# Start-up load order, K rotary partner rows by DMA, layer-1 norm sums in split fp32r, and the ordering of the final stores

A Trainium2 kernel in Tile, reviewed for correctness before it was run.

## The reference

~~~python
import jax, jax.numpy as jnp
from jax import lax
import numpy as np
D_MODEL = 1024
BATCH = 1
SEQ = 512
DEPTH = 2
DEC_BATCH = 8
DEC_SEQ = 1
PAST_LEN = 2048
PAGE_SIZE = 128
CONV_WIDTH = D_MODEL
CONV_KERNEL = 31
CONV_BUF = CONV_KERNEL - 1
N_HEADS = 16
HEAD_DIM = 64
N_KV_HEADS = 2
GROUP = N_HEADS // N_KV_HEADS
ATTN_WIDTH = N_HEADS * HEAD_DIM
KV_WIDTH = N_KV_HEADS * HEAD_DIM
WINDOW = 128
BLOCK = 128
ROPE_DIM = HEAD_DIM // 4
ROPE_THETA = 500000.0
EPS = 1e-6
NEG = -1e30
IN_SIZES = (2 * CONV_WIDTH, CONV_WIDTH, ATTN_WIDTH, KV_WIDTH, KV_WIDTH, ATTN_WIDTH, D_MODEL, D_MODEL)
IN_COLS = sum(IN_SIZES)
kernel_name = "hybrid_conformer_swa_sink_gated_step"
def rms_norm(x, g):
    xf = x.astype(jnp.float32)
    y = xf * lax.rsqrt(jnp.mean(xf * xf, axis=-1, keepdims=True) + EPS)
    return (y * g.astype(jnp.float32)).astype(x.dtype)
def layer_norm(x, g, b):
    xf = x.astype(jnp.float32)
    mu = jnp.mean(xf, axis=-1, keepdims=True)
    var = jnp.mean(jnp.square(xf - mu), axis=-1, keepdims=True)
    y = (xf - mu) * lax.rsqrt(var + EPS)
    return (y * g.astype(jnp.float32) + b.astype(jnp.float32)).astype(x.dtype)
def partial_rope(x, pos):
    half = ROPE_DIM // 2
    inv = ROPE_THETA ** (-jnp.arange(0, ROPE_DIM, 2, dtype=jnp.float32) / ROPE_DIM)
    ang = pos.astype(jnp.float32)[:, None] * inv[None, :]
    cos = jnp.cos(ang)[None, :, None, :]
    sin = jnp.sin(ang)[None, :, None, :]
    xf = x.astype(jnp.float32)
    x1, x2, rest = xf[..., :half], xf[..., half:ROPE_DIM], xf[..., ROPE_DIM:]
    out = jnp.concatenate([x1 * cos - x2 * sin, x2 * cos + x1 * sin, rest], axis=-1)
    return out.astype(x.dtype)
def split_in(z):
    idx = np.cumsum(np.array(IN_SIZES))[:-1].tolist()
    return jnp.split(z, idx, axis=-1)
def sink_attention(q, k, v, mask, sinks):
    s = jnp.einsum('nbqkgd,nbskd->nbkgqs', q.astype(jnp.float32), k.astype(jnp.float32))
    s = s * (HEAD_DIM ** -0.5)
    s = jnp.where(mask[None, :, None, None], s, NEG)
    sk = sinks.astype(jnp.float32).reshape(1, 1, N_KV_HEADS, GROUP, 1, 1)
    m = jnp.maximum(jnp.max(s, axis=-1, keepdims=True), sk)
    p = jnp.exp(s - m)
    denom = jnp.sum(p, axis=-1, keepdims=True) + jnp.exp(sk - m)
    o = jnp.einsum('nbkgqs,nbskd->nbqkgd', p / denom, v.astype(jnp.float32))
    return o.astype(q.dtype)
def attend_prompt(q, k, v, sinks):
    n, t = q.shape[0], q.shape[1]
    nb = t // BLOCK
    qb = q.reshape(n, nb, BLOCK, N_KV_HEADS, GROUP, HEAD_DIM)
    kb = k.reshape(n, nb, BLOCK, N_KV_HEADS, HEAD_DIM)
    vb = v.reshape(n, nb, BLOCK, N_KV_HEADS, HEAD_DIM)
    zero = jnp.zeros_like(kb[:, :1])
    kk = jnp.concatenate([jnp.concatenate([zero, kb[:, :-1]], axis=1), kb], axis=2)
    vv = jnp.concatenate([jnp.concatenate([zero, vb[:, :-1]], axis=1), vb], axis=2)
    i = jnp.arange(BLOCK)[None, :, None]
    j = jnp.arange(2 * BLOCK)[None, None, :]
    blk = jnp.arange(nb)[:, None, None]
    diff = BLOCK + i - j
    kpos = (blk - 1) * BLOCK + j
    mask = (diff >= 0) & (diff < WINDOW) & (kpos >= 0)
    o = sink_attention(qb, kk, vv, mask, sinks)
    return o.reshape(n, t, ATTN_WIDTH), k[:, -WINDOW:], v[:, -WINDOW:]
def make_attend_sample(k_buf, v_buf):
    def attend_sample(q, k, v, sinks):
        n, t = q.shape[0], q.shape[1]
        kk = jnp.concatenate([k_buf, k], axis=1)
        vv = jnp.concatenate([v_buf, v], axis=1)
        qpos = PAST_LEN + jnp.arange(t)
        kpos = jnp.concatenate([PAST_LEN - WINDOW + jnp.arange(WINDOW), qpos])
        diff = qpos[:, None] - kpos[None, :]
        mask = ((diff >= 0) & (diff < WINDOW))[None]
        qb = q.reshape(n, 1, t, N_KV_HEADS, GROUP, HEAD_DIM)
        o = sink_attention(qb, kk[:, None], vv[:, None], mask, sinks)
        return o.reshape(n, t, ATTN_WIDTH), kk[:, -WINDOW:], vv[:, -WINDOW:]
    return attend_sample
def hybrid_layer(x, pos, conv_buf, attend, norm_g, w_in, conv_w, conv_b, ln_g, ln_b,
                 w_conv_out, sinks, w_attn_out, w_out):
    n, t, _ = x.shape
    h = rms_norm(x, norm_g)
    z = jnp.einsum('ntd,dc->ntc', h, w_in)
    glu, gate_a, q, k, v, gate_b, mg_a, mg_b = split_in(z)
    u = glu[..., :CONV_WIDTH] * jax.nn.sigmoid(glu[..., CONV_WIDTH:])
    full = jnp.concatenate([conv_buf, u], axis=1)
    c = lax.conv_general_dilated(full, conv_w[:, None, :], window_strides=(1,), padding='VALID',
                                 dimension_numbers=('NWC', 'WIO', 'NWC'),
                                 feature_group_count=CONV_WIDTH) + conv_b
    c = jax.nn.silu(layer_norm(c, ln_g, ln_b)) * jax.nn.silu(gate_a)
    y_a = jnp.einsum('ntc,cd->ntd', c, w_conv_out)
    new_conv = full[:, -CONV_BUF:]
    q = partial_rope(q.reshape(n, t, N_HEADS, HEAD_DIM), pos)
    k = partial_rope(k.reshape(n, t, N_KV_HEADS, HEAD_DIM), pos)
    v = v.reshape(n, t, N_KV_HEADS, HEAD_DIM)
    o, new_k, new_v = attend(q, k, v, sinks)
    y_b = jnp.einsum('nte,ed->ntd', o * jax.nn.silu(gate_b), w_attn_out)
    y = jax.nn.sigmoid(mg_a) * y_a + jax.nn.sigmoid(mg_b) * y_b
    return x + jnp.einsum('ntd,de->nte', y, w_out), new_conv, new_k, new_v
def setup_inputs(seed: int = 0) -> dict:
    key = jax.random.key(seed)
    ks = jax.random.split(key, 17)
    f = jnp.float32
    nrm = lambda k, shape, s: jax.random.normal(k, shape, f) * s
    return {
        "x_prompt": nrm(ks[0], (BATCH, SEQ, D_MODEL), 1.0),
        "x_sample": nrm(ks[1], (DEC_BATCH, DEC_SEQ, D_MODEL), 1.0),
        "state_conv": nrm(ks[2], (DEPTH, DEC_BATCH, CONV_BUF, CONV_WIDTH), 0.5),
        "cache_k_win": nrm(ks[3], (DEPTH, DEC_BATCH, WINDOW, N_KV_HEADS, HEAD_DIM), 1.0),
        "cache_v_win": nrm(ks[4], (DEPTH, DEC_BATCH, WINDOW, N_KV_HEADS, HEAD_DIM), 1.0),
        "norm_g": 1.0 + nrm(ks[5], (DEPTH, D_MODEL), 0.1),
        "w_in": nrm(ks[6], (DEPTH, D_MODEL, IN_COLS), D_MODEL ** -0.5),
        "conv_w": nrm(ks[7], (DEPTH, CONV_KERNEL, CONV_WIDTH), CONV_KERNEL ** -0.5),
        "conv_b": nrm(ks[8], (DEPTH, CONV_WIDTH), 0.02),
        "conv_ln_g": 1.0 + nrm(ks[9], (DEPTH, CONV_WIDTH), 0.1),
        "conv_ln_b": nrm(ks[10], (DEPTH, CONV_WIDTH), 0.02),
        "w_conv_out": nrm(ks[11], (DEPTH, CONV_WIDTH, D_MODEL), CONV_WIDTH ** -0.5),
        "attn_sinks": nrm(ks[12], (DEPTH, N_HEADS), 0.5),
        "w_attn_out": nrm(ks[13], (DEPTH, ATTN_WIDTH, D_MODEL), ATTN_WIDTH ** -0.5),
        "w_out": nrm(ks[14], (DEPTH, D_MODEL, D_MODEL), D_MODEL ** -0.5),
        "final_norm_g": 1.0 + nrm(ks[15], (D_MODEL,), 0.1),
    }
def reference(x_prompt, x_sample, state_conv, cache_k_win, cache_v_win, norm_g, w_in, conv_w,
              conv_b, conv_ln_g, conv_ln_b, w_conv_out, attn_sinks, w_attn_out, w_out, final_norm_g):
    t_p = x_prompt.shape[1]
    t_s = x_sample.shape[1]
    pos_p = jnp.arange(t_p)
    pos_s = PAST_LEN + jnp.arange(t_s)
    hp, hs = x_prompt, x_sample
    conv_p, k_p, v_p, conv_s, k_s, v_s = [], [], [], [], [], []
    for l in range(DEPTH):
        params = (norm_g[l], w_in[l], conv_w[l], conv_b[l], conv_ln_g[l], conv_ln_b[l],
                  w_conv_out[l], attn_sinks[l], w_attn_out[l], w_out[l])
        zero_buf = jnp.zeros((hp.shape[0], CONV_BUF, CONV_WIDTH), hp.dtype)
        hp, c1, k1, v1 = hybrid_layer(hp, pos_p, zero_buf, attend_prompt, *params)
        hs, c2, k2, v2 = hybrid_layer(hs, pos_s, state_conv[l],
                                      make_attend_sample(cache_k_win[l], cache_v_win[l]), *params)
        conv_p.append(c1); k_p.append(k1); v_p.append(v1)
        conv_s.append(c2); k_s.append(k2); v_s.append(v2)
    y_prompt = rms_norm(hp, final_norm_g)
    y_sample = rms_norm(hs, final_norm_g)
    new_conv_prompt = jnp.stack(conv_p)
    new_k_prompt = jnp.stack(k_p)
    new_v_prompt = jnp.stack(v_p)
    new_conv_sample = jnp.stack(conv_s)
    new_k_sample = jnp.stack(k_s)
    new_v_sample = jnp.stack(v_s)
    return (y_prompt, y_sample, new_conv_prompt, new_k_prompt, new_v_prompt,
            new_conv_sample, new_k_sample, new_v_sample)
_drawn_inputs = setup_inputs
def setup_inputs(seed=0):
    import zlib
    import numpy as np
    out = dict(_drawn_inputs(seed))
    spreads = {}
    factors = {'conv_b': 5.031, 'conv_ln_b': 8.0, 'attn_sinks': 8.0}
    for name, (base, spread) in spreads.items():
        noise = np.random.default_rng([zlib.crc32(name.encode()), seed]).standard_normal(out[name].shape)
        drawn = base * np.exp(spread * noise) if base else spread * noise
        out[name] = __import__('jax').numpy.asarray(drawn.astype(out[name].dtype))
    for name, factor in factors.items():
        out[name] = (out[name] * factor).astype(out[name].dtype)
    return out
~~~

## The kernel before

This version passed the check below.

~~~python
from contextlib import ExitStack
import numpy as np
import concourse.bass as bass
import concourse.tile as tile
from concourse import mybir
from concourse._compat import with_exitstack
F32 = mybir.dt.float32
F32R = mybir.dt.float32r
AF = mybir.ActivationFunctionType
ALU = mybir.AluOpType
D = 1024
L = 2
T = 512
NS = 8
TOK = T + NS
HALF = TOK // 2
KT = 8
TAPS = 31
PAD = TAPS - 1
HD = 64
PAST = 2048
EPS = 1e-6
WARM = 7
NEG = -8e30
O_GA, O_Q, O_K, O_V, O_GB, O_MA, O_MB = 2048, 3072, 4096, 4224, 4352, 5376, 6400
N_W = 82
W_GLU, W_K, W_V, W_Q, W_GB, W_MB, W_MA, W_GA, W_YB, W_YA, W_OUT = (
    0, 16, 17, 18, 26, 34, 42, 50, 58, 66, 74)
P_G, P_CW, P_CB, P_LG, P_LB, P_SK, P_SS = 0, 8, 256, 264, 272, 280, 296
N_P = 297
C_ID, C_SW, C_MASK, C_FG = 0, 128, 256, 512
N_C = 520
@with_exitstack
def hybrid_step(ctx, tc, x_in, w_in, par, const, rope, conv_st, kc_in, vc_in,
                y_out, ncp, nkp, nvp, ncs, nks, nvs):
    nc = tc.nc
    V, A, PE, G = nc.vector, nc.scalar, nc.tensor, nc.gpsimd
    cst = ctx.enter_context(tc.tile_pool(name="cst", bufs=1))
    wp = ctx.enter_context(tc.tile_pool(name="wp", bufs=3))
    gp = ctx.enter_context(tc.tile_pool(name="gp", bufs=42))
    up = ctx.enter_context(tc.tile_pool(name="up", bufs=8))
    ap = ctx.enter_context(tc.tile_pool(name="ap", bufs=2))
    sp = ctx.enter_context(tc.tile_pool(name="sp", bufs=4))
    mmp = ctx.enter_context(tc.tile_pool(name="mmp", bufs=2, space=bass.MemoryType.PSUM))
    psS = ctx.enter_context(tc.tile_pool(name="psS", bufs=2, space=bass.MemoryType.PSUM))
    psT = ctx.enter_context(tc.tile_pool(name="psT", bufs=1, space=bass.MemoryType.PSUM))
    psV = ctx.enter_context(tc.tile_pool(name="psV", bufs=1, space=bass.MemoryType.PSUM))
    dr = ctx.enter_context(tc.tile_pool(name="dr", bufs=2, space=bass.MemoryType.DRAM))
    uid = [0]
    mark = [None, None, None]
    def name(p):
        uid[0] += 1
        return f"{p}{uid[0]}"
    def g(dt=F32):
        return gp.tile([128, TOK], dt, tag="g", name=name("g"))
    def og(dt=F32):
        return gp.tile([128, TOK], dt, tag="o", bufs=16, name=name("o"))
    def two(t):
        return t.rearrange("p (a b) -> p a b", a=2)
    def sbank():
        return psS.tile([128, 512], F32, tag="S", name=name("S"))
    def small(n):
        return sp.tile([128, n], F32, tag=f"sm{n}", name=name("sm"))
    def tmp(tag, bufs, n=TOK):
        return ap.tile([128, n], F32, tag=tag, bufs=bufs, name=name(tag))
    con = cst.tile([128, N_C], F32, name="con")
    ident = con[:, C_ID:C_ID + 128]
    swap = con[:, C_SW:C_SW + 128]
    ones = cst.tile([128, 128], F32, name="ones")
    V.memset(ones, 1.0)
    eps = cst.tile([128, 1], F32, name="eps")
    V.memset(eps, EPS)
    def split(src, n=TOK, new=g):
        hi, lo = new(F32R), new(F32R)
        A.copy(hi[:, :n], src)
        mark[0] = V.tensor_tensor(lo[:, :n], src, hi[:, :n].bitcast(F32), op=ALU.subtract)
        return hi, lo
    class Unit:
        def __init__(self, l, idx, hs, los, spare=False, load=True):
            self.hs, self.los = hs, los
            self.raw = wp.tile([128, KT, 128], F32, tag="raw", bufs=2, name=name("raw"))
            self.src = w_in[l, idx].rearrange("p (k c) -> p k c", k=KT)
            self.hi = wp.tile([128, KT, 128], F32R, tag="whi", name=name("whi"))
            self.lo = wp.tile([128, KT, 128], F32R, tag="wlo", name=name("wlo"))
            if load:
                self.load(slice(0, KT))
                self.parts(slice(0, KT))
            if spare:
                banks = [psT.tile([128, 512], F32, tag="T", name=name("T")),
                         psV.tile([128, 512], F32, tag="V", name=name("V"))]
                self.acc = [b[:, :HALF] for b in banks]
            else:
                mm = mmp.tile([128, 2, 512], F32, tag="mm", name=name("mm"))
                self.ps = mm[:, :, :HALF]
                self.acc = [self.ps[:, 0, :], self.ps[:, 1, :]]
        def load(self, ks):
            nc.sync.dma_start(self.raw[:, ks, :], self.src[:, ks, :])
        def parts(self, ks):
            mark[2] = A.copy(self.hi[:, ks, :], self.raw[:, ks, :])
            mark[0] = V.tensor_tensor(self.lo[:, ks, :], self.raw[:, ks, :],
                                      self.hi[:, ks, :].bitcast(F32), op=ALU.subtract)
        def step(self, hf, k):
            c = slice(hf * HALF, (hf + 1) * HALF)
            for j, (a, b) in enumerate(((self.hi, self.hs), (self.lo, self.hs),
                                        (self.hi, self.los))):
                mark[1] = PE.matmul(self.acc[hf], a[:, k, :], b[k][:, c],
                                    start=(k == 0 and j == 0), stop=(k == KT - 1 and j == 2))
        def half(self, hf):
            for k in range(KT):
                self.step(hf, k)
            return self.acc[hf]
        def both(self):
            self.half(0)
            self.half(1)
            return self.ps
    class Sum:
        def __init__(self):
            self.first, self.acc, self.left = {}, None, {}
        def add(self, i, v, halves=(0, 1)):
            if i == 7 and len(halves) == 1:
                self.left[halves[0]] = two(v)[:, halves[0], :]
                return
            c = slice(halves[0] * HALF, (halves[-1] + 1) * HALF)
            if i == 0:
                self.first[halves] = v
                if self.acc is None:
                    self.acc = tmp("ssum", 1)
                return
            one = self.first.pop(halves, self.acc)
            V.tensor_tensor(self.acc[:, c], one[:, c], v[:, c], op=ALU.add)
        def total(self, hf):
            ps = sbank()[:, :HALF]
            last = self.left.get(hf)
            PE.matmul(ps, ones, two(self.acc)[:, hf, :], start=True, stop=last is None)
            if last is not None:
                PE.matmul(ps, ones, last, start=False, stop=True)
            return ps
        def totals(self):
            return [self.total(0), self.total(1)]
    def rstd(sums, halves=(0, 1)):
        y0, v, a = tmp("y0", 1), tmp("v", 1), tmp("a", 1)
        c = slice(halves[0] * HALF, (halves[-1] + 1) * HALF)
        for hf, s in zip(halves, sums):
            h = slice(hf * HALF, (hf + 1) * HALF)
            A.activation(y0[:, h], s, AF.Ln, bias=eps, scale=1.0 / D)
            V.tensor_scalar(v[:, h], s, 1.0 / D, EPS, op0=ALU.mult, op1=ALU.add)
        y0, v, a = y0[:, c], v[:, c], a[:, c]
        A.activation(y0, y0, AF.Exp, scale=-0.5)
        V.scalar_tensor_tensor(a, y0, -0.5, y0, op0=ALU.mult, op1=ALU.mult)
        V.tensor_tensor(v, v, a, op=ALU.mult)
        V.scalar_tensor_tensor(v, v, 1.5, y0, op0=ALU.add, op1=ALU.mult)
        return v
    def log_exp():
        return tc.keep_in_program_order(A.preload_act_table_set("natural_log_exp_and_others")).ins
    def square(x):
        s = tmp("sq", 3)
        A.activation(s, x, AF.Square)
        return s
    def params(l):
        pt = cst.tile([128, N_P], F32, tag="par", bufs=2, name=f"par{l}")
        (nc.gpsimd if l else nc.scalar).dma_start(pt, par[l])
        return pt
    def first_units(l):
        return [Unit(l, W_GLU, xh, xl), Unit(l, W_GLU + 1, xh, xl)]
    def rows(x, i):
        w = pt[:, P_G + i:P_G + i + 1]
        a, b = g(F32R), g(F32R)
        mark[2] = A.mul(a, x, w)
        mark[0] = V.scalar_tensor_tensor(b, x, w, a.bitcast(F32), op0=ALU.mult, op1=ALU.subtract)
        xh.append(a)
        xl.append(b)
        xs.append(x)
    warm = sbank()
    for _ in range(WARM):
        PE.matmul(warm[:, :128], ones, ones, start=True, stop=True)
    xs, xh, xl, sq = [], [], [], Sum()
    first = [Unit(0, W_GLU + i, xh, xl, load=False) for i in range(2)]
    xt = [g() for _ in range(KT)]
    head, rest = slice(0, 2), slice(2, KT)
    nc.scalar.dma_start(xt[0], x_in[:, 0, :])
    pt = params(0)
    log_exp()
    first[0].load(head)
    first[1].load(head)
    nc.sync.dma_start(xt[1], x_in[:, 1, :])
    first[0].load(rest)
    nc.sync.dma_start(xt[2], x_in[:, 2, :])
    first[1].load(rest)
    for i in range(3, KT):
        nc.sync.dma_start(xt[i], x_in[:, i, :])
    def after(work, *args):
        with tc.issue_after(mark[0].ins), tc.issue_after(mark[2].ins):
            work(*args)
    def squares():
        for i in range(KT):
            sq.add(i, square(xt[i]))
    first[0].parts(head)
    after(rows, xt[0], 0)
    after(first[1].parts, head)
    after(rows, xt[1], 1)
    after(first[0].parts, rest)
    after(rows, xt[2], 2)
    after(first[1].parts, rest)
    for i in range(3, KT):
        after(rows, xt[i], i)
    after(squares)
    nc.sync.dma_start(con, const)
    xres = None
    for l in range(L):
        last = l + 1 == L
        nsk = cst.tile([128, 17], F32, tag="nsk", bufs=2, name=f"nsk{l}")
        with tc.issue_after(mark[0].ins):
            V.tensor_scalar(nsk, pt[:, P_SK:P_SK + 17], -1.0, None, op0=ALU.mult)
        us, st = [], []
        hh, hl = [], []
        def normed(lo, hi):
            for i in range(lo, hi):
                h = tmp("sq", 3)
                V.scalar_tensor_tensor(h, xs[i], pt[:, P_G + i:P_G + i + 1], R,
                                       op0=ALU.mult, op1=ALU.mult)
                a, b = split(h)
                hh.append(a)
                hl.append(b)
            return mark[0].ins
        EARLY = 3
        for i in range(KT):
            if i % 2 == 0:
                s = g()
                nc.gpsimd.dma_start(s[:, :2 * NS * TAPS], conv_st[l, :, i // 2, :])
                st.append(s[:, :2 * NS * TAPS].rearrange("p (i n k) -> p i n k", i=2, n=NS))
            src = (xh, xl) if i < EARLY else (hh, hl)
            if i == 0:
                for k in range(KT):
                    for u in first:
                        u.step(0, k)
                        u.step(1, k)
                R = rstd(sq.totals())
                a, b = first
            else:
                a = Unit(l, W_GLU + 2 * i, *src, spare=(i == 1))
                a.half(0)
                a.half(1)
            u = up.tile([128, PAD + TOK], F32, tag="u", name=f"u{l}_{i}")
            G.memset(u[:, :PAD], 0.0)
            uu = two(u[:, PAD:])
            sg = g()
            if i < EARLY:
                for hf in range(2):
                    A.copy(two(sg)[:, hf, :], a.acc[hf])
                if i > 0:
                    b = Unit(l, W_GLU + 2 * i + 1, *src)
                    b.both()
                A.copy(uu, b.ps)
                ready = normed((0, 3, 6)[i], (3, 6, 8)[i])
                V.tensor_tensor(sg, sg, R, op=ALU.mult)
                A.activation(sg, sg, AF.Sigmoid)
                V.tensor_tensor(sg, sg, R, op=ALU.mult)
                V.tensor_tensor(uu, uu, two(sg), op=ALU.mult)
            else:
                A.activation(two(sg), a.ps, AF.Sigmoid)
                z1 = Unit(l, W_GLU + 2 * i + 1, *src).both()
                V.tensor_tensor(uu, z1, two(sg), op=ALU.mult)
            V.tensor_copy(st[i // 2][:, i % 2, :, PAD:], u[:, PAD + T:].unsqueeze(2))
            nc.gpsimd.dma_start(ncp[l, :, i, :], u[:, T:T + PAD])
            us.append(u)
            if i % 2 == 1:
                nc.gpsimd.dma_start(ncs[l, :, i // 2, :],
                                    st[i // 2].rearrange("p i n k -> p (i n k)"))
                i0, pair = i - 1, (i - 1, i)
                n2 = 2 * NS * TAPS
                pr = tmp("sq", 3)[:, :n2]
                pr4 = pr.rearrange("p (i n k) -> p i n k", i=2, n=NS)
                wv = pt[:, P_CW + TAPS * i0:P_CW + TAPS * (i0 + 2)].rearrange("p (i k) -> p i k", i=2)
                for i in pair:
                    V.tensor_tensor(pr4[:, i - i0], st[i0 // 2][:, i - i0],
                                    wv[:, i - i0].unsqueeze(1).broadcast_to([128, NS, TAPS]),
                                    op=ALU.mult)
                sm = small(16)
                V.tensor_reduce(sm, pr.rearrange("p (m k) -> p m k", k=TAPS),
                                axis=mybir.AxisListType.X, op=ALU.add)
                for i in pair:
                    V.tensor_scalar(us[i][:, PAD + T:], sm[:, (i - i0) * NS:(i - i0 + 1) * NS],
                                    pt[:, P_CB + i:P_CB + i + 1], None, op0=ALU.add)
        kps = Unit(l, W_K, hh, hl).both()
        kn, kcos, ksin, krot = g(), g(), g(), g()
        nc.gpsimd.dma_start(kcos, rope[2])
        nc.gpsimd.dma_start(ksin, rope[3])
        A.copy(two(kn), kps)
        V.tensor_tensor(krot, kn, kcos, op=ALU.mult)
        vps = Unit(l, W_V, hh, hl).both()
        vt = g()
        A.copy(two(vt), vps)
        nc.gpsimd.dma_start(nvp[l], vt[:, T - 128:T])
        for hf in range(2):
            c = slice(hf * HALF, (hf + 1) * HALF)
            kss = sbank()
            PE.matmul(kss[:, :HALF], swap, kn[:, c], start=True, stop=True)
            V.tensor_tensor(ksin[:, c], kss[:, :HALF], ksin[:, c], op=ALU.mult)
        V.tensor_tensor(krot, krot, ksin, op=ALU.add)
        nc.gpsimd.dma_start(nkp[l], krot[:, T - 128:T])
        KH, KL = [], []
        for kv in range(2):
            a, b = g(F32R), g(F32R)
            own, oth = slice(kv * 64, kv * 64 + 64), slice(64 - kv * 64, 128 - kv * 64)
            A.copy(a[own, :T], krot[own, :T])
            A.copy(a[oth, :T], krot[own, :T])
            V.tensor_tensor(b[own, :T], krot[own, :T], a[own, :T].bitcast(F32), op=ALU.subtract)
            V.tensor_tensor(b[oth, :T], krot[own, :T], a[own, :T].bitcast(F32), op=ALU.subtract)
            KH.append(a)
            KL.append(b)
        kc = []
        for j in range(2):
            t = g()
            c4 = t[:, :512].rearrange("p (n s) -> p n s", n=4)
            nc.gpsimd.dma_start(t[:, :512], kc_in[l, :, j, :])
            V.tensor_copy(c4[:, :, 0:1], krot[:, T + 4 * j:T + 4 * j + 4].unsqueeze(2))
            nc.gpsimd.dma_start(nks[l, :, j, :], t[:, :512])
            kc.append(c4)
        qscr = dr.tile([16, 128, T], F32, tag="qscr", name=f"qscr{l}")
        qsam = dr.tile([16, HD, NS], F32, tag="qsam", name=f"qsam{l}")
        cosx, sinx = g(), g()
        nc.gpsimd.dma_start(cosx, rope[0])
        nc.gpsimd.dma_start(sinx, rope[1])
        def q_store(e, src):
            a, b = split(src[:, :T], T)
            for j, t in ((0, a), (HD, b)):
                nc.sync.dma_start(qscr[:, j + 8 * e:j + 8 * e + 8, :], t[:, :T].bitcast(F32))
            nc.gpsimd.dma_start(qsam[:, 8 * e:8 * e + 8, :], src[:, T:])
        x1p = Unit(l, W_Q, hh, hl).both()
        x1, x1c, x1s = g(), g(), g()
        A.copy(two(x1), x1p)
        V.tensor_tensor(x1c, x1, cosx, op=ALU.mult)
        V.tensor_tensor(x1s, x1, sinx, op=ALU.mult)
        vtp = sbank()
        for b in range(4):
            PE.transpose(vtp[:, b * 128:(b + 1) * 128], vt[:, b * 128:(b + 1) * 128], ident)
        vb = g()
        A.copy(vb[:, :512], vtp)
        vsp = sbank()
        PE.transpose(vsp[:NS, :128], vt[:, T:], ident)
        vrow = g()
        A.copy(vrow[:NS, :128], vsp[:NS, :128])
        vscr = dr.tile([NS, 128], F32, tag="vscr", name=f"vscr{l}")
        nc.gpsimd.dma_start(vscr, vrow[:NS, :128])
        vc = []
        for j in range(2):
            t = g()
            c4 = t[:, :512].rearrange("p (n s) -> p n s", n=4)
            nc.gpsimd.dma_start(t[:, :512], vc_in[l, :, j, :])
            nc.gpsimd.dma_start(c4[0:1, :, :], vscr[4 * j:4 * j + 4, :].unsqueeze(0))
            nc.gpsimd.dma_start(nvs[l, :, j, :], t[:, :512])
            vc.append(c4)
        x2p = Unit(l, W_Q + 1, hh, hl).both()
        x2, x2c, x2s = g(), g(), g()
        A.copy(two(x2), x2p)
        for e in range(2, 8):
            q = Unit(l, W_Q + e, hh, hl).both()
            qe = tmp("sq", 3)
            A.copy(two(qe), q)
            if e == 2:
                V.tensor_tensor(x2s, x2, sinx, op=ALU.mult)
                V.tensor_tensor(x2c, x2, cosx, op=ALU.mult)
                V.tensor_tensor(x1c, x1c, x2s, op=ALU.subtract)
                V.tensor_tensor(x2c, x2c, x1s, op=ALU.add)
                q_store(0, x1c)
                q_store(1, x2c)
            q_store(e, qe)
        qn = g()
        qn3 = qn[:, :128].rearrange("p (t v n) -> p t v n", t=8, v=2)
        G.memset(qn[:, :128], 0.0)
        for kv in range(2):
            src = qsam.rearrange("(t v) d n -> v d t n", v=2)[kv]
            nc.gpsimd.dma_start(qn3[kv * 64:kv * 64 + 64, :, kv, :], src)
        qs = {}
        def load_q(t):
            for kv in range(2):
                q = g(F32R)
                nc.sync.dma_start(q[:, :T].bitcast(F32), qscr[2 * t + kv])
                qs[t, kv] = q
        sgb = []
        for t in range(8):
            ps = Unit(l, W_GB + t, hh, hl).both()
            s = g()
            A.activation(two(s), ps, AF.Silu)
            sgb.append(s)
            if t == 3:
                load_q(0)
        log_exp()
        smp = {}
        def sample_scores():
            ss = sbank()
            for j in range(2):
                qb = g()
                G.memset(qb[:, :512], 0.0)
                qb3 = qb[:, :512].rearrange("p (n m) -> p n m", n=4)
                for n in range(4):
                    nn = 4 * j + n
                    V.tensor_copy(qb3[:, n, nn * 16:nn * 16 + 16],
                                  qn[:, :128].rearrange("p (h n) -> p h n", n=NS)[:, :, nn])
                    PE.matmul(ss[:, :128], qb3[:, n, :], kc[j][:, n, :],
                              start=(nn == 0), stop=(nn == 7))
            ns = g()
            mn, den = small(1), small(1)
            V.tensor_scalar(ns[:, :128], ss[:, :128], -0.125, None, op0=ALU.mult)
            V.tensor_copy(ns[:, 128:129], nsk[:, 16:17])
            V.tensor_reduce(mn, ns[:, :129], axis=mybir.AxisListType.X, op=ALU.min)
            A.activation(ns[:, :129], ns[:, :129], AF.Exp, bias=mn, scale=-1.0, accum_out=den)
            V.reciprocal(den, den)
            V.tensor_scalar(ns[:, :128], ns[:, :128], den, None, op0=ALU.mult)
            smp["p"] = ns
        def sample_transpose():
            pst = psT.tile([128, 512], F32, tag="T", name=name("pst"))
            PE.transpose(pst[:, :128], smp["p"][:, :128], ident)
            pss = g()
            A.copy(pss[:, :128], pst[:, :128])
            smp["pt"] = pss
        def sample_values():
            pvs = psV.tile([128, 512], F32, tag="V", name=name("pvs"))
            for n in range(NS):
                PE.matmul(pvs[:, n * 16:n * 16 + 16], vc[n // 4][:, n % 4, :],
                          smp["pt"][:, n * 16:n * 16 + 16], start=True, stop=True)
            osam = g()
            A.copy(osam[:, :128], pvs[:, :128])
            smp["o"] = osam[:, :128].rearrange("p (n h) -> p n h", n=NS)
        oh, ol, mgb, mga = [], [], [], []
        pts, probs = {}, {}
        exp_ins = [None]
        def scores(t, b):
            if b == 0:
                if t < 7:
                    load_q(t + 1)
                pts[t] = ap.tile([128, 2, 7, 128], F32, tag="pts", bufs=1, name=name("pts"))
            k0, nk = (0, 128) if b == 0 else ((b - 1) * 128, 256)
            S3 = sbank().rearrange("p (v k) -> p v k", v=2)
            for kv in range(2):
                for j, K in enumerate((KH, KL)):
                    PE.matmul(S3[:, kv, :], qs[t, kv][:, b * 128:b * 128 + 128],
                              K[kv][:, k0:k0 + 256], start=(j == 0), stop=(j == 1))
            p = ap.tile([128, 2, 257], F32, tag="p", bufs=4, name=name("p"))
            nm, dn = small(2), small(2)
            G.tensor_copy(p[:, :, nk:nk + 1], nsk[:, 2 * t:2 * t + 2].unsqueeze(2))
            for kv in range(2):
                V.tensor_tensor_reduce(
                    out=p[:, kv, :nk], in0=S3[:, kv, :nk],
                    in1=con[:, C_MASK + 256 - nk:C_MASK + 256],
                    op0=ALU.add, op1=ALU.min, scale=-0.125,
                    scalar=nsk[:, 2 * t + kv:2 * t + kv + 1], accum_out=nm[:, kv:kv + 1])
            for kv in range(2):
                exp_ins[0] = A.activation(p[:, kv, :nk + 1], p[:, kv, :nk + 1], AF.Exp,
                                          bias=nm[:, kv:kv + 1], scale=-1.0,
                                          accum_out=dn[:, kv:kv + 1])
            V.reciprocal(dn, dn)
            A.mul(p[:, 0, :nk], p[:, 0, :nk], dn[:, 0:1])
            V.tensor_scalar(p[:, 1, :nk], p[:, 1, :nk], dn[:, 1:2], None, op0=ALU.mult)
            probs[t, b] = p
        def transposes(t, b):
            p = probs.pop((t, b))
            PT = psT.tile([128, 2, 2, 128], F32, tag="T", name=name("PT"))
            nb = 1 if b == 0 else 2
            for kv in range(2):
                for kb in range(nb):
                    PE.transpose(PT[:, kv, kb, :], p[:, kv, kb * 128:kb * 128 + 128], ident)
            j0 = 2 * b + 1 - nb
            A.copy(pts[t][:, :, j0:j0 + nb, :], PT[:, :, :nb, :])
        def values(t):
            pv = psV.tile([128, 512], F32, tag="V", name=name("pv"))
            for j in (2, 0, 1, 3):
                nb = 2 if j < 3 else 1
                for kv in range(2):
                    PE.matmul(pv[kv * 64:kv * 64 + 64, j * 128:(j + nb) * 128],
                              vb[:, j * 128 + kv * 64:j * 128 + kv * 64 + 64],
                              pts[t][:, kv, 2 * j:2 * j + nb, :].rearrange("p a b -> p (a b)"),
                              start=(j == 2), stop=(j == 3))
            o = tmp("sq", 3)
            V.tensor_tensor(o[:, :T], pv, sgb[t][:, :T], op=ALU.mult)
            for kv in range(2):
                r = slice(kv * 64, kv * 64 + 64)
                V.tensor_tensor(o[r, T:], smp["o"][r, :, 2 * t + kv], sgb[t][r, T:], op=ALU.mult)
            a, b = split(o, new=og)
            oh.append(a)
            ol.append(b)
        LAG = 3
        order = [(t, b) for t in range(8) for b in range(4)]
        cur = None
        for n in range(len(order) + LAG + 1):
            if n < len(order):
                scores(*order[n])
                if n == 0:
                    sample_scores()
                if n % 2 == 0:
                    cur = Unit(l, (W_MB, W_MA)[n // 2 % 2] + n // 4, hh, hl)
                cur.half(n % 2)
                if n % 2 == 1:
                    m = g()
                    A.copy(two(m), cur.ps)
                    (mgb, mga)[n // 2 % 2].append(m)
            if n == 2:
                sample_transpose()
            if n == 4:
                sample_values()
            if n > LAG and order[n - LAG - 1][1] == 3:
                values(order[n - LAG - 1][0])
            if LAG <= n < len(order) + LAG:
                transposes(*order[n - LAG])
        def cw(i, k):
            c = P_CW + TAPS * i + k
            return pt[:, c:c + 1]
        prio = tc.cur_priority
        tc.cur_priority = prio + 2000
        with tc.issue_after(ready):
            for i0 in range(0, KT, 2):
                pair = (i0, i0 + 1)
                acc = {i: tmp("acc", 2, T) for i in pair}
                for i in pair:
                    A.activation(acc[i], us[i][:, 0:T], AF.Identity,
                                 bias=pt[:, P_CB + i:P_CB + i + 1], scale=cw(i, 0))
                for k in range(1, TAPS):
                    for i in pair:
                        dst = acc[i] if k < TAPS - 1 else us[i][:, PAD:PAD + T]
                        V.scalar_tensor_tensor(dst, us[i][:, k:k + T], cw(i, k), acc[i],
                                               op0=ALU.mult, op1=ALU.add)
        tc.cur_priority = prio
        cs = [u[:, PAD:] for u in us]
        sm = Sum()
        for i, c in enumerate(cs):
            sm.add(i, c)
        mu = tmp("a", 1)
        for hf, s in enumerate(sm.totals()):
            A.mul(two(mu)[:, hf, :], s, -1.0 / D)
        sm = Sum()
        for i, c in enumerate(cs):
            V.tensor_tensor(c, c, mu, op=ALU.add)
            sm.add(i, square(c))
        R2 = rstd(sm.totals())
        for c in cs:
            V.tensor_tensor(c, c, R2, op=ALU.mult)
        sga = []
        for i in range(KT):
            ps = Unit(l, W_GA + i, hh, hl).both()
            s = g()
            A.copy(two(s), ps)
            sga.append(s)
            with tc.issue_after(exp_ins[0].ins):
                A.activation(mgb[i], mgb[i], AF.Sigmoid)
                A.activation(mga[i], mga[i], AF.Sigmoid)
                sg = tmp("sq", 3)
                A.activation(sg, s, AF.Sigmoid)
            V.tensor_tensor(s, s, sg, op=ALU.mult)
        ch, cl = [], []
        for i in range(KT):
            c = cs[i]
            e = tmp("sq", 3)
            A.activation(e, c, AF.Silu, bias=pt[:, P_LB + i:P_LB + i + 1],
                         scale=pt[:, P_LG + i:P_LG + i + 1])
            V.tensor_tensor(e, e, sga[i], op=ALU.mult)
            a, b = split(e)
            ch.append(a)
            cl.append(b)
            ps = Unit(l, W_YB + i, oh, ol).both()
            V.tensor_tensor(two(mgb[i]), ps, two(mgb[i]), op=ALU.mult)
        yh, yl = [], []
        for i in range(KT):
            ps = Unit(l, W_YA + i, ch, cl).both()
            V.tensor_tensor(two(mga[i]), ps, two(mga[i]), op=ALU.mult)
            V.tensor_tensor(mga[i], mga[i], mgb[i], op=ALU.add)
            a, b = split(mga[i], new=og)
            yh.append(a)
            yl.append(b)
        log_exp()
        xr = []
        def residual():
            x = g()
            i = len(xr)
            nc.sync.dma_start(x, x_in[:, i, :] if l == 0 else xres[:, i, :])
            xr.append(x)
        if not last:
            nres = dr.tile([128, KT, TOK], F32, tag="xres", bufs=1, name=f"xres{l}")
            pt = params(l + 1)
            xs, xh, xl, sq = [], [], [], Sum()
            for i in range(KT):
                residual()
            for i in range(KT):
                ps = Unit(l, W_OUT + i, yh, yl).both()
                x = xr[i]
                V.tensor_tensor(two(x), ps, two(x), op=ALU.add)
                rows(x, i)
                sq.add(i, square(x))
                nc.gpsimd.dma_start(nres[:, i, :], x)
            first = first_units(l + 1)
            xres = nres
            continue
        sq = Sum()
        def finish(i, u, hf):
            x = two(xr[i])[:, hf, :]
            V.tensor_tensor(x, u.half(hf), x, op=ALU.add)
            s = tmp("sq", 3)
            A.activation(two(s)[:, hf, :], x, AF.Square)
            sq.add(i, s, (hf,))
        def scale(hf):
            return rstd([sq.total(hf)], (hf,))
        def store(hf, R):
            for i in range(KT):
                x = two(xr[i])[:, hf, :]
                V.scalar_tensor_tensor(x, x, con[:, C_FG + i:C_FG + i + 1], R,
                                       op0=ALU.mult, op1=ALU.mult)
                (nc.sync if i % 2 else nc.scalar).dma_start(
                    y_out[:, i, hf * HALF:(hf + 1) * HALF], x)
        units = []
        for i in range(KT):
            residual()
            u = Unit(l, W_OUT + i, yh, yl, spare=(i == 7))
            finish(i, u, 0)
            if i < 5:
                finish(i, u, 1)
            else:
                units.append(u)
        with tc.issue_after(mark[1].ins):
            R = scale(0)
            for i, u in zip((5, 6, 7), units):
                finish(i, u, 1)
            store(0, R)
            store(1, scale(1))
def _columns():
    r = np.arange(128)
    cols = []
    for i in range(8):
        cols.append(1024 + 128 * i + r)
        cols.append(128 * i + r)
    cols.append(O_K + r)
    cols.append(O_V + r)
    hp, i = r // 8, r % 8
    head = (hp % 2) * 8 + hp // 2
    for e in range(8):
        cols.append(O_Q + head * HD + 8 * e + i)
    kv, d = r // HD, r % HD
    rows_b = [(kv * 8 + t) * HD + d for t in range(8)]
    for t in range(8):
        cols.append(O_GB + rows_b[t])
    for base in (O_MB, O_MA, O_GA):
        for t in range(8):
            cols.append(base + 128 * t + r)
    return np.concatenate(cols), np.concatenate(rows_b)
def _constants():
    f = np.float32
    con = np.zeros((128, N_C), f)
    r = np.arange(128)
    con[r, C_ID + r] = 1
    d = r % HD
    partner = np.where(d < 8, r + 8, np.where(d < 16, r - 8, r))
    con[r, C_SW + partner] = 1
    j = np.arange(256)[None, :]
    q = r[:, None]
    ok = np.where(j < 128, j > q, j - 128 <= q)
    con[:, C_MASK:C_MASK + 256] = np.where(ok, 0, NEG)
    pos = np.concatenate([np.arange(T), np.full(NS, PAST)]).astype(f)
    inv = (f(500000.0) ** (-np.arange(0, 16, 2, dtype=f) / f(16))).astype(f)
    ang = pos[None, :] * inv[:, None]
    cos, sin = np.cos(ang).astype(f), np.sin(ang).astype(f)
    rope = np.zeros((4, 128, TOK), f)
    rope[0] = cos[r % 8]
    rope[1] = sin[r % 8]
    rope[2] = np.where((d < 16)[:, None], cos[d % 8], 1)
    rope[3] = np.where((d < 8)[:, None], -sin[d % 8], np.where((d < 16)[:, None], sin[d % 8], 0))
    return con, rope.astype(f)
def kernel(**inputs):
    import concourse.bacc as bacc
    from concourse.bass_utils import run_bass_kernel_spmd
    a = {k: np.asarray(v) for k, v in inputs.items()}
    con, rope = _constants()
    cols, rows_b = _columns()
    con[:, C_FG:C_FG + 8] = a["final_norm_g"].reshape(8, 128).T
    x = np.concatenate([a["x_prompt"][0], a["x_sample"][:, 0]], 0)
    x = x.T.reshape(KT, 128, TOK).transpose(1, 0, 2)
    w = np.concatenate([a["w_in"][:, :, cols], a["w_attn_out"][:, rows_b], a["w_conv_out"],
                        a["w_out"]], 2)
    w = w.reshape(L, KT, 128, N_W, 128).transpose(0, 3, 2, 1, 4).reshape(L, N_W, 128, KT * 128)
    def chan(v):
        return v.reshape(L, KT, 128).transpose(0, 2, 1)
    hp = np.arange(16)
    sk = a["attn_sinks"][:, (hp % 2) * 8 + hp // 2]
    par = np.concatenate([
        chan(a["norm_g"]),
        a["conv_w"].reshape(L, TAPS, KT, 128).transpose(0, 3, 2, 1).reshape(L, 128, KT * TAPS),
        chan(a["conv_b"]), chan(a["conv_ln_g"]), chan(a["conv_ln_b"]),
        np.repeat(sk[:, None], 128, 1),
        np.tile(sk, (1, 8))[:, :, None]], 2)
    cs = np.zeros((L, 128, KT, NS, TAPS), np.float32)
    cs[..., :PAD] = a["state_conv"].reshape(L, NS, PAD, KT, 128).transpose(0, 4, 3, 1, 2)
    cs = cs.reshape(L, 128, KT // 2, 2 * NS * TAPS)
    kc = a["cache_k_win"].reshape(L, NS, 128, 128).transpose(0, 3, 1, 2).reshape(L, 128, 2, 512)
    vc = a["cache_v_win"].reshape(L, NS, 128, 128).transpose(0, 2, 1, 3).reshape(L, 128, 2, 512)
    nc = bacc.Bacc("TRN2", target_bir_lowering=False, num_devices=1)
    arrays, args = {}, []
    for name, v in (("x", x), ("w", w), ("par", par), ("con", con), ("rope", rope),
                    ("conv_state", cs), ("kc", kc), ("vc", vc)):
        v = np.ascontiguousarray(v)
        arrays[name] = v
        args.append(nc.dram_tensor(name, v.shape, mybir.dt.from_np(v.dtype),
                                   kind="ExternalInput").ap())
    for name, shape in (("y", (128, KT, TOK)), ("ncp", (L, 128, KT, PAD)), ("nkp", (L, 128, 128)),
                        ("nvp", (L, 128, 128)), ("ncs", (L, 128, KT // 2, 2 * NS * TAPS)),
                        ("nks", (L, 128, 2, 512)), ("nvs", (L, 128, 2, 512))):
        args.append(nc.dram_tensor(name, shape, F32, kind="ExternalOutput").ap())
    with tile.TileContext(nc, schedule_with_timeline_sim=True) as tc:
        hybrid_step(tc, *args)
    r = run_bass_kernel_spmd(nc, [arrays], core_ids=[0]).results[0]
    y = r["y"].transpose(2, 1, 0).reshape(TOK, D)
    ncp = r["ncp"].transpose(0, 3, 2, 1).reshape(L, 1, PAD, D)
    nkp = r["nkp"].transpose(0, 2, 1).reshape(L, 1, 128, 2, HD)
    nvp = r["nvp"].transpose(0, 2, 1).reshape(L, 1, 128, 2, HD)
    ncs = r["ncs"].reshape(L, 128, KT, NS, TAPS)[..., 1:]
    ncs = ncs.transpose(0, 3, 4, 2, 1).reshape(L, NS, PAD, D)
    nks = np.roll(r["nks"].reshape(L, 128, NS, 128), -1, 3)
    nks = nks.transpose(0, 2, 3, 1).reshape(L, NS, 128, 2, HD)
    nvs = np.roll(r["nvs"].reshape(L, 128, NS, 128), -1, 1)
    nvs = nvs.transpose(0, 2, 1, 3).reshape(L, NS, 128, 2, HD)
    out = (y[:T][None], y[T:][:, None], ncp, nkp, nvp, ncs, nks, nvs)
    return tuple(np.ascontiguousarray(o) for o in out)
~~~

## The change

The change trims the start and the tail of a two-layer hybrid step. The first two weight units arrive in three pieces interleaved with the input tiles, and layer 0's parameters are loaded as a small urgent part and a later rest. The K rotary partner rows are fetched by four small SBUF-to-SBUF DMAs into a zeroed tile, which replaces a permutation matmul. Layer 1's RMS totals use two fast fp32r matmuls over a hi/lo split, and the last stores are queued behind chosen vector instructions so that the closing sums come first.

~~~diff
--- before.py
+++ after.py
@@ -19,18 +19,18 @@
 PAD = TAPS - 1
 HD = 64
 PAST = 2048
 EPS = 1e-6
-WARM = 7
+WARM = 9
 NEG = -8e30
 O_GA, O_Q, O_K, O_V, O_GB, O_MA, O_MB = 2048, 3072, 4096, 4224, 4352, 5376, 6400
 N_W = 82
 W_GLU, W_K, W_V, W_Q, W_GB, W_MB, W_MA, W_GA, W_YB, W_YA, W_OUT = (
     0, 16, 17, 18, 26, 34, 42, 50, 58, 66, 74)
 P_G, P_CW, P_CB, P_LG, P_LB, P_SK, P_SS = 0, 8, 256, 264, 272, 280, 296
 N_P = 297
-C_ID, C_SW, C_MASK, C_FG = 0, 128, 256, 512
-N_C = 520
+C_ID, C_MASK, C_FG = 0, 128, 384
+N_C = 392
 @with_exitstack
 def hybrid_step(ctx, tc, x_in, w_in, par, const, rope, conv_st, kc_in, vc_in,
                 y_out, ncp, nkp, nvp, ncs, nks, nvs):
     nc = tc.nc
@@ -64,11 +64,11 @@
     def tmp(tag, bufs, n=TOK):
         return ap.tile([128, n], F32, tag=tag, bufs=bufs, name=name(tag))
     con = cst.tile([128, N_C], F32, name="con")
     ident = con[:, C_ID:C_ID + 128]
-    swap = con[:, C_SW:C_SW + 128]
     ones = cst.tile([128, 128], F32, name="ones")
     V.memset(ones, 1.0)
+    ones_r = cst.tile([128, 128], F32R, name="onesr")
     eps = cst.tile([128, 1], F32, name="eps")
     V.memset(eps, EPS)
     def split(src, n=TOK, new=g):
         hi, lo = new(F32R), new(F32R)
@@ -126,9 +126,9 @@
                 if self.acc is None:
                     self.acc = tmp("ssum", 1)
                 return
             one = self.first.pop(halves, self.acc)
-            V.tensor_tensor(self.acc[:, c], one[:, c], v[:, c], op=ALU.add)
+            return V.tensor_tensor(self.acc[:, c], one[:, c], v[:, c], op=ALU.add)
         def total(self, hf):
             ps = sbank()[:, :HALF]
             last = self.left.get(hf)
             PE.matmul(ps, ones, two(self.acc)[:, hf, :], start=True, stop=last is None)
@@ -136,8 +136,14 @@
                 PE.matmul(ps, ones, last, start=False, stop=True)
             return ps
         def totals(self):
             return [self.total(0), self.total(1)]
+        def totals_of_parts(self):
+            parts, sums = split(self.acc), [sbank()[:, :HALF] for _ in range(2)]
+            for hf, ps in enumerate(sums):
+                for j, t in enumerate(parts):
+                    PE.matmul(ps, ones_r, two(t)[:, hf, :], start=(j == 0), stop=(j == 1))
+            return sums
     def rstd(sums, halves=(0, 1)):
         y0, v, a = tmp("y0", 1), tmp("v", 1), tmp("a", 1)
         c = slice(halves[0] * HALF, (halves[-1] + 1) * HALF)
         for hf, s in zip(halves, sums):
@@ -157,9 +163,12 @@
         A.activation(s, x, AF.Square)
         return s
     def params(l):
         pt = cst.tile([128, N_P], F32, tag="par", bufs=2, name=f"par{l}")
-        (nc.gpsimd if l else nc.scalar).dma_start(pt, par[l])
+        if l:
+            nc.sync.dma_start(pt, par[l])
+        else:
+            nc.scalar.dma_start(pt[:, :P_CW], par[l, :, :P_CW])
         return pt
     def first_units(l):
         return [Unit(l, W_GLU, xh, xl), Unit(l, W_GLU + 1, xh, xl)]
     def rows(x, i):
@@ -175,37 +184,30 @@
         PE.matmul(warm[:, :128], ones, ones, start=True, stop=True)
     xs, xh, xl, sq = [], [], [], Sum()
     first = [Unit(0, W_GLU + i, xh, xl, load=False) for i in range(2)]
     xt = [g() for _ in range(KT)]
-    head, rest = slice(0, 2), slice(2, KT)
-    nc.scalar.dma_start(xt[0], x_in[:, 0, :])
+    pieces = slice(0, 2), slice(2, 4), slice(4, KT)
     pt = params(0)
     log_exp()
-    first[0].load(head)
-    first[1].load(head)
-    nc.sync.dma_start(xt[1], x_in[:, 1, :])
-    first[0].load(rest)
-    nc.sync.dma_start(xt[2], x_in[:, 2, :])
-    first[1].load(rest)
-    for i in range(3, KT):
+    for i in range(KT):
+        if i < 6:
+            first[i % 2].load(pieces[i // 2])
         nc.sync.dma_start(xt[i], x_in[:, i, :])
+    nc.sync.dma_start(pt[:, P_CW:], par[0, :, P_CW:])
     def after(work, *args):
         with tc.issue_after(mark[0].ins), tc.issue_after(mark[2].ins):
             work(*args)
     def squares():
         for i in range(KT):
             sq.add(i, square(xt[i]))
-    first[0].parts(head)
-    after(rows, xt[0], 0)
-    after(first[1].parts, head)
-    after(rows, xt[1], 1)
-    after(first[0].parts, rest)
-    after(rows, xt[2], 2)
-    after(first[1].parts, rest)
-    for i in range(3, KT):
+    first[0].parts(pieces[0])
+    for i in range(KT):
+        if 0 < i < 6:
+            after(first[i % 2].parts, pieces[i // 2])
         after(rows, xt[i], i)
     after(squares)
     nc.sync.dma_start(con, const)
+    A.copy(ones_r, ones)
     xres = None
     for l in range(L):
         last = l + 1 == L
         nsk = cst.tile([128, 17], F32, tag="nsk", bufs=2, name=f"nsk{l}")
@@ -225,17 +227,18 @@
         EARLY = 3
         for i in range(KT):
             if i % 2 == 0:
                 s = g()
-                nc.gpsimd.dma_start(s[:, :2 * NS * TAPS], conv_st[l, :, i // 2, :])
+                (nc.gpsimd if l else nc.sync).dma_start(s[:, :2 * NS * TAPS],
+                                                        conv_st[l, :, i // 2, :])
                 st.append(s[:, :2 * NS * TAPS].rearrange("p (i n k) -> p i n k", i=2, n=NS))
             src = (xh, xl) if i < EARLY else (hh, hl)
             if i == 0:
                 for k in range(KT):
                     for u in first:
                         u.step(0, k)
                         u.step(1, k)
-                R = rstd(sq.totals())
+                R = rstd(sq.totals_of_parts() if l else sq.totals())
                 a, b = first
             else:
                 a = Unit(l, W_GLU + 2 * i, *src, spare=(i == 1))
                 a.half(0)
@@ -281,23 +284,23 @@
                 for i in pair:
                     V.tensor_scalar(us[i][:, PAD + T:], sm[:, (i - i0) * NS:(i - i0 + 1) * NS],
                                     pt[:, P_CB + i:P_CB + i + 1], None, op0=ALU.add)
         kps = Unit(l, W_K, hh, hl).both()
-        kn, kcos, ksin, krot = g(), g(), g(), g()
+        kn, ks, kcos, ksin, krot = g(), g(), g(), g(), g()
+        G.memset(ks, 0.0)
         nc.gpsimd.dma_start(kcos, rope[2])
         nc.gpsimd.dma_start(ksin, rope[3])
         A.copy(two(kn), kps)
+        for r in (0, HD):
+            for d in (0, 8):
+                nc.gpsimd.dma_start(ks[r + d:r + d + 8, :], kn[r + 8 - d:r + 16 - d, :])
         V.tensor_tensor(krot, kn, kcos, op=ALU.mult)
         vps = Unit(l, W_V, hh, hl).both()
         vt = g()
         A.copy(two(vt), vps)
         nc.gpsimd.dma_start(nvp[l], vt[:, T - 128:T])
-        for hf in range(2):
-            c = slice(hf * HALF, (hf + 1) * HALF)
-            kss = sbank()
-            PE.matmul(kss[:, :HALF], swap, kn[:, c], start=True, stop=True)
-            V.tensor_tensor(ksin[:, c], kss[:, :HALF], ksin[:, c], op=ALU.mult)
-        V.tensor_tensor(krot, krot, ksin, op=ALU.add)
+        V.tensor_tensor(ks, ks, ksin, op=ALU.mult)
+        V.tensor_tensor(krot, krot, ks, op=ALU.add)
         nc.gpsimd.dma_start(nkp[l], krot[:, T - 128:T])
         KH, KL = [], []
         for kv in range(2):
             a, b = g(F32R), g(F32R)
@@ -591,16 +594,16 @@
             continue
         sq = Sum()
         def finish(i, u, hf):
             x = two(xr[i])[:, hf, :]
-            V.tensor_tensor(x, u.half(hf), x, op=ALU.add)
+            done = V.tensor_tensor(x, u.half(hf), x, op=ALU.add)
             s = tmp("sq", 3)
             A.activation(two(s)[:, hf, :], x, AF.Square)
-            sq.add(i, s, (hf,))
+            return sq.add(i, s, (hf,)) or done
         def scale(hf):
             return rstd([sq.total(hf)], (hf,))
-        def store(hf, R):
-            for i in range(KT):
+        def store(hf, R, i0, i1):
+            for i in range(i0, i1):
                 x = two(xr[i])[:, hf, :]
                 V.scalar_tensor_tensor(x, x, con[:, C_FG + i:C_FG + i + 1], R,
                                        op0=ALU.mult, op1=ALU.mult)
                 (nc.sync if i % 2 else nc.scalar).dma_start(
@@ -615,12 +618,17 @@
             else:
                 units.append(u)
         with tc.issue_after(mark[1].ins):
             R = scale(0)
-            for i, u in zip((5, 6, 7), units):
-                finish(i, u, 1)
-            store(0, R)
-            store(1, scale(1))
+            finish(5, units[0], 1)
+            six = finish(6, units[1], 1)
+            last = finish(7, units[2], 1)
+            store(0, R, 0, 1)
+            with tc.issue_after(six.ins):
+                store(0, R, 1, 5)
+            with tc.issue_after(last.ins):
+                store(0, R, 5, KT)
+            store(1, scale(1), 0, KT)
 def _columns():
     r = np.arange(128)
     cols = []
     for i in range(8):
@@ -645,10 +653,8 @@
     con = np.zeros((128, N_C), f)
     r = np.arange(128)
     con[r, C_ID + r] = 1
     d = r % HD
-    partner = np.where(d < 8, r + 8, np.where(d < 16, r - 8, r))
-    con[r, C_SW + partner] = 1
     j = np.arange(256)[None, :]
     q = r[:, None]
     ok = np.where(j < 128, j > q, j - 128 <= q)
     con[:, C_MASK:C_MASK + 256] = np.where(ok, 0, NEG)
~~~

## The check

The check is the build for the chip, then a run in the instruction-level simulator with its race detector on. The run must end, and the outputs must be finite and agree with the reference within bounds. The ways it can end:

A. it passes
B. a data race: two accesses to the same memory (SBUF, PSUM or DRAM) that nothing orders, a PSUM bank conflict among them
C. a semaphore race: a wait that different increments can meet, or an increment or clear that is not ordered with a wait and can change what the wait sees
D. deadlock or hang: instructions wait on each other for ever, whether the build finds the cycle, the simulator stops, or the run times out
E. NaN or inf turns up in an output or on the way
F. wrong values: finite, but they differ from the reference by more than the check allows
G. a read of memory that was never written or still holds another tile's data, or an access out of bounds
H. the build refuses the kernel: no space, an operand or instruction that the hardware rules do not allow, or a check of the builder such as low-precision accumulation
I. the chip stops the program with an error

## The review, before the run

**Rotary partner for K.** This is the largest change of data path.
- `G.memset(ks, 0.0)` writes all 520 columns on 128 partitions, so no byte of `ks` is unwritten.
- The four DMAs give `ks[0:8]<-kn[8:16]`, `ks[8:16]<-kn[0:8]`, `ks[64:72]<-kn[72:80]` and `ks[72:80]<-kn[64:72]`. That is the old `partner` map.
- The old matrix passed the other rows through and multiplied them by a zero in `rope[3]`. Now zero meets zero.
- The order memset, DMA, `V.tensor_tensor(ks, ks, ksin)` and the order `A.copy(two(kn), kps)` before the DMA reads both go through tile accesses, so Tile supplies the waits. The four destinations are disjoint.

**Slots of tag `g` (42).**
- At K the live tiles are at most `hh`/`hl` 16, plus `kn, ks, kcos, ksin, krot` 5, plus `vt` 1, which makes at most 22.
- The tight place is n=31 of the attention loop. There `hh`/`hl` 16, `mgb`/`mga` 16, `KH`/`KL` 4, `sgb` 2, `qs` 2, `vb` 1 and the sample output 1 make 42. `ks` is dead by then, so that count does not change.
- At the start of layer 1, `xs`/`xh`/`xl` 24, `st` 1 and the new split's 2 make 27. The two split tiles die after the sums, and the later peak in `normed` is 32 in code order.

**fp32r sums.**
- `ones_r` is an F32R tile written by `A.copy(ones_r, ones)`, so the operand is rounded by its producer as in `split`. The value 1.0 is exact.
- `split(self.acc)` covers all 520 columns. Each half has its own bank with `start=(j == 0), stop=(j == 1)`, so no group clears another's bits.
- hi plus lo keeps nearly full fp32 accuracy.
- `self.acc` holds all eight squares in layer 1, because `add` with the default halves never uses `left`.

**Constants.** `C_MASK=128`, `C_FG=384` and `N_C=392` are consistent on host and device, and no use of `C_SW` remains. `con` shrinks by 512 bytes per partition and `ones_r` adds 512, so SBUF use is level.

**Parameter split.** Columns 0 to 7 come by `nc.scalar` and columns 8 to 296 by `nc.sync`. The ranges are disjoint and complete. `rows` needs only `P_G`. `nsk` and the conv taps read the second part and depend on its DMA. Layer 1 loads the whole row.

**First weight pieces.** For i=0..5, `first[i % 2].load(pieces[i // 2])` covers 0:2, 2:4 and 4:8 of both units. `parts` repeats the same pairing, with `first[0].parts(pieces[0])` done before the loop. `mark[0]` and `mark[2]` are set before the first `after`.

**Tail.**
- `add` returns None for i=0 and for i=7 with one half, and `or done` covers both, so `six.ins` and `last.ins` exist.
- Rebinding `last` happens after its final test in the last layer.
- The stores wait on `six` and `last`, and neither depends on a store, so there is no cycle.
- `scale(1)` reuses `v`, which has one buffer, only after `store(0, R, 5, KT)`, as before.
- `store(0, …)` touches half 0 of `xr[i]` while `finish(i, u, 1)` touches half 1.
- The `sq` and PSUM counts are unchanged: 4+2+1+1 = 8 banks.

**Queue moves.** `conv_st` in layer 0 and `par` in layer 1 move to `sync`. Neither consumer relies on queue order. `WARM = 9` only lengthens an unread warm-up.

The place that deserves the least trust is the memset plus SBUF-to-SBUF DMAs into `ks`, because it mixes Pool and DMA writers on one tile. Its overlaps are all visible to Tile. The nested `issue_after` around the stores comes next.

Chances: A 91%, B 2%, C 1%, D 2%, E 0.5%, F 1%, G 1%, H 1%, I 0.5%.

Forecast: A

## The result

The version passed the check. It also gave the right result on a Trainium2 chip.

## Which parts matter

Each of these was run through the same check:

- the change without its part at lines 161 to 204 (from `(nc.gpsimd if l else nc.scalar).dma_start(pt, par[l])`) of the kernel before: passed the check

## Why

The check passed and the chip gave the right result. One further run, without the change's part at lines 161 to 204, also passed. The load order, piece split and parameter split of the start are therefore not needed by the rest, and the K path, fp32r sums and tail also hold over the old start.

**K partner rows.** `G.memset(ks, 0.0)` comes first and covers the whole tile. Four DMAs then overwrite rows 0:8, 8:16, 64:72 and 72:80 from the rows eight away. `V.tensor_tensor(ks, ks, ksin, op=ALU.mult)` reads the result.
- The three steps overlap on one tile, so Tile orders Pool write, DMA write and vector read. The reads of `kn` follow `A.copy(two(kn), kps)` in the same way.
- Queue position plays no part. The Trainium skill's page "DMA: Bandwidth & Descriptors" says a DMA's data is known to have landed only at its full completion count.
- The memset is essential although `rope[3]` is zero on the other rows. Without it the multiply would read bytes of `ks` that nothing wrote. In a slot used before, the simulator refuses the read of an earlier tile's bytes (not run).
- Exchanging the row offsets on the `kn` side alone would give finite wrong keys (not run).

**Layer 1 totals.** `split(self.acc)` makes hi and lo, and `ones_r` holds exact ones, so the two matmuls add nearly the whole fp32 value.
- Each half has its own `sbank()` tile and one group, `start=(j == 0), stop=(j == 1)`. By the skill's page "PSUM — Partial Sum Buffer", a second group's start in the same bank and quadrants would clear the bits of a group still open there. Two banks rule that out.
- The `add` calls that feed these totals, at the end of layer 0, use default halves, so all eight squares are in `self.acc` and none in `left`. The final layer's half-wise closing sum keeps its last square in `left`, and it still calls `total`, which handles that.

**Parameters.** Layer 0 writes columns 0 to 7 by `par[l, :, :P_CW]` and the rest by `par[0, :, P_CW:]`. `rows` reads only the first eight columns. `nsk`, the conv weights and the biases read the second piece, and their access waits for that DMA. Dropping the second load would leave 289 columns unwritten (not run).

**Tail.** In code order the holders `six` and `last` come before every store. The vector multiplies of `store(0, R, 1, 5)` have order edges behind `six` and those of `store(0, R, 5, KT)` behind `last`; `store(0, R, 0, 1)` and the half-1 stores have neither edge. Neither holder reads anything a store produces or waits for a slot that a store frees, so the edges form no cycle.
- For i=7 with one half, `add` returns None, and `or done` supplies the instruction. Without it, `last.ins` would fail while the kernel is traced (not run).
- `v`, `a` and `y0` have one buffer each. `scale(1)` comes after every `store(0, …)` in code, so the release of the old `R` precedes its reuse.

**Slots.** Counted in code order, the `g` tag peaks at exactly its 42 slots from n=25 to the scores of n=27 in the attention loop: `hh`/`hl` 16, `mgb`/`mga` 13, `KH`/`KL` 4, `qs` 4, `sgb` 3, `vb` 1 and the sample output 1. The new `ks` and the two split tiles live elsewhere, at counts of about 22 and 27. A tile held from K through that loop would have raised that count to 43 (not run).

The evidence does not settle how much accuracy margin the fp32r sums leave. It also does not show whether any of the reorderings saves time. No run isolates the K path, the sums or the tail.

## On a chip

The chip run gave the right result, so correctness on those inputs is closed. What stays open is timing: nothing shown says whether the extra DMAs for the K rows or the new store order make the kernel faster. The first point rests on the reported chip run, the second on nothing shown.

## The review in hindsight

The forecast was right. The step that decided it was the per-tile tracing of `ks`: "`G.memset(ks, 0.0)` writes all 520 columns on 128 partitions, so no byte of `ks` is unwritten", together with the check that the four DMA ranges reproduce the old `partner` map. The slot count of 42, with the remark that `ks` is dead by then, closed the other real danger. Its place is off: in code order 42 is reached from n=25 to n=27, while at n=31 `KH`/`KL` and `qs` have their last use in `scores(7, 3)`, before the sixteenth `m` is written.

One wording is loose. "The stores wait on `six` and `last`" describes `issue_after`, which adds an order edge only to instructions on the engine of `six` or `last`, and the code puts it on tiles 1 to 7 of half 0 alone. The store DMAs follow through their data dependence on the vector results. The conclusion that no cycle exists still holds.

## What to carry to other kernels

When a matmul permutation becomes a partial copy, check that the rows it no longer writes are initialised, even if a later factor is zero. When a fully used pool gains tiles, count live tiles at the old peak and at the new use, in code order. When helpers return instructions for ordering, check every branch that returns nothing and place each holder before its waiter. When one load is split in two, check that the ranges cover everything any later reader touches.
